# A change to a kernel

A Trainium2 kernel in Tile for eight cores. Each change is traced through the code before it is run; then its result is given, and at the end why.

## The inputs

From the reference program:

~~~python
D_MODEL = 1024
BATCH = 1
SEQ = 1024
DEPTH = 2
N_META = 16
N_MIXERS = 2
N_A_LAYERS = (DEPTH + 1) // 2
N_B_LAYERS = DEPTH // 2
SC_WIDTH = 3
D_RNN = 1280
RG_BLOCKS = 10
RG_BLOCK_DIM = D_RNN // RG_BLOCKS
RG_CONV_WIDTH = 4
RG_C = 8.0
D_FF = 2816
FFN_CONV_WIDTH = 3
RMS_EPS = 1e-6
kernel_name = "hybrid_shortconv_rglru_convffn"
_first_inputs = setup_float32
_narrow_inputs = setup_float32
~~~

The reference program's inputs, by name, type and shape, before any split over the cores:

~~~text
x: bfloat16 [1, 1024, 1024]
meta_tokens: bfloat16 [16, 1024]
norm_mix_g: bfloat16 [2, 1024]
norm_ffn_g: bfloat16 [2, 1024]
final_norm_g: bfloat16 [1024]
sc_w_in: bfloat16 [1, 1024, 3072]
sc_conv_w: bfloat16 [1, 3, 1024]
sc_w_out: bfloat16 [1, 1024, 1024]
rg_w_in: bfloat16 [1, 1024, 2560]
rg_conv_w: bfloat16 [1, 4, 1280]
rg_conv_b: bfloat16 [1, 1280]
rg_w_gate_a: bfloat16 [1, 10, 128, 128]
rg_b_gate_a: bfloat16 [1, 1280]
rg_w_gate_x: bfloat16 [1, 10, 128, 128]
rg_b_gate_x: bfloat16 [1, 1280]
rg_lambda: bfloat16 [1, 1280]
rg_w_out: bfloat16 [1, 1280, 1024]
ffn_w_up: bfloat16 [2, 1024, 5632]
ffn_conv_w: bfloat16 [2, 3, 5632]
ffn_w_down: bfloat16 [2, 2816, 1024]
~~~

## The kernel

This version passes the check below. Parts that the changes do not touch are left out, as marked.

~~~python
import numpy as np
import concourse.bass as bass
from concourse import mybir
from concourse.libnrt import (
    PhysicalAddress,
    get_dma_mask_from_physical,
    logical_to_physical_core_id,
)
from concourse.kernels.custom_comms.operand import DstId, remote_transfer
from concourse.masks import make_identity
BF = mybir.dt.bfloat16
F32 = mybir.dt.float32
I32 = mybir.dt.int32
ACTF = mybir.ActivationFunctionType
OP = mybir.AluOpType
GROUPS = [list(range(8))]
EPS = 1e-6
NT = 272
CH = ((0, 144), (144, 272))
def input_shard_spec():
    return {
        "sc_conv_w": (None, None, "hbm"),
# ... lines 23 to 33 left out
def kernel(tc, ins, outs):
    nc = tc.nc
    x, meta, out = ins["x"], ins["meta_tokens"], outs[0]
    V, S, P, T = nc.vector, nc.scalar, nc.gpsimd, nc.tensor
# ... lines 38 to 55 left out
    with const as cp, wpool as wp, apool as ap, tpool as tp, psum as pp:
        def ps_up(name="pu"):
            return pp.tile([128, 512], F32, tag="up", bufs=5, name=name)
        def ps_dn(name="pd"):
            return pp.tile([128, 512], F32, tag="dn", bufs=2, name=name)
        def ps_st(name="pst"):
            return pp.tile([128, 512], F32, tag="st", bufs=1, name=name)
        recent = []
        def wload(dst, src, after=None):
            inst = nc.sync.dma_start(out=dst, in_=src)
            for dep in ([after] if after is not None else []) + recent[-4:-3]:
                tc.add_manual_dep(
                    inst.ins,
                    dep.ins.name,
                    mybir.DependencyInfo(mybir.DependencyClass.Sync, mybir.DependencyReason.DATA),
                    reason="bounded dma queue",
                )
            recent.append(inst)
        rows = 256
        xt = [ap.tile([128, 1024], BF, tag="o", bufs=2, name=f"x{c}") for c in range(2)]
        mt = ap.tile([32, 1024], BF, tag="hbf", bufs=1, name="mt")
        ctab = cp.tile([128, 20], F32, name="ctab")
        mrow = cp.tile([16, 128], BF, name="mrow")
        prow = cp.tile([68, 128], BF, name="prow")
        frow = [cp.tile([66, 256], BF, name=f"frow{l}") for l in range(2)]
        gfin = cp.tile([128, 1024], BF, name="gfin")
# ... lines 82 to 98 left out
        scin = [wp.tile([128, 8, 3, 256], BF, tag=f"W0_{q}", name=f"scin{q}") for q in range(2)]
# ... lines 100 to 115 left out
        scout = wp.tile([128, 4, 1024], BF, tag="S", name="scout")
# ... lines 117 to 121 left out
        def load_up(l):
            tiles = []
            for q in range(6):
                w = 256 if q < 5 else 128
                t = wp.tile([128, 8, 2, 256], BF, tag="up", bufs=6, name=f"up{l}_{q}")
                for i in range(2):
                    for k in range(2):
# ... lines 129 to 131 left out
                        )
                tiles.append(t)
            return tiles
        def load_dn(l, after=None):
            ts = [wp.tile([128, 6, 1024], BF, tag=f"dn_{q}", name=f"dn{l}_{q}") for q in range(2)]
            for f in range(11):
                wload(ts[f // 6][:, f % 6, :], dn_d[l][:, f, :], after if f == 0 else None)
            return ts
        up0 = load_up(0)
        nc.sync.dma_start(
            out=gfin[:], in_=ins["final_norm_g"][:].unsqueeze(0).broadcast_to([128, 1024])
        )
        dn0 = load_dn(0)
        E = mybir.EngineType
        order = tc.manual_schedule(engines={E.PE, E.DVE, E.Activation, E.Pool})
        order.__enter__()
        ident = cp.tile([128, 128], BF, name="ident")
        make_identity(nc, ident[:])
        ones = cp.tile([128, 128], BF, name="ones")
        onec = cp.tile([128, 1], BF, name="onec")
        half = cp.tile([128, 128], BF, name="half")
        V.memset(ones[:], 1.0)
        V.memset(onec[:], 1.0 / 1024.0)
        V.tensor_scalar(out=half[:], in0=ident[:], scalar1=0.5, scalar2=None, op0=OP.mult)
        e0 = cp.tile([32, 16], BF, name="e0")
        recv = [[cp.tile([128, 8, CH[c][1] - CH[c][0]], BF, name=f"recv{s}_{c}") for c in range(2)] for s in range(2)]
        frecv = [cp.tile([128, 512], BF, name=f"frecv{q}") for q in range(4)]
        ag = cp.tile([128, 8, 10], F32, name="ag")
        for f in frecv:
            P.memset(f[:], 0.0)
        hT = cp.tile([128, 8, NT], BF, name="hT")
        pr = cp.tile([128, 84], F32, name="pr")
        cf = cp.tile([128, 5], F32, name="cf")
        hb = cp.tile([128, 10], F32, name="hb")
        G_MIX, G_FFN, SCW, RGW, RGB, BA, BX, LAM = 0, 16, 32, 44, 64, 69, 74, 79
        pend = []
        fw = [cp.tile([128, 6, 11], F32, name=f"fwsel{l}") for l in range(2)]
        def col(i):
            return pr[:, i : i + 1]
        def x_chunk(c, nm):
            s, e = CH[c]
            o = 16 if c == 0 else 0
            for kk in range(4):
                ps = ps_up("px")
                v = ps[:].rearrange("p (i n) -> p i n", i=2)
                for i in range(2):
                    ks = slice((2 * kk + i) * 128, (2 * kk + i) * 128 + 128)
                    T.matmul(v[:, i, o : o + 128], xt[c][:, ks], ident[:], start=i == 0, stop=c == 1 and i == 1)
                    if c == 0:
                        T.matmul(v[:, i, 0:16], mt[:, ks], e0[:], start=False, stop=i == 1)
                (S.copy if c else V.tensor_copy)(hT[:, 2 * kk : 2 * kk + 2, s:e], v[:, :, 0 : e - s])
                S.activation(nm.sq[:, 2 * kk : 2 * kk + 2, : e - s], v[:, :, 0 : e - s], ACTF.Square)
        def mix_params():
            ps = ps_st("ppm")
            T.matmul(ps[:, 0:16], mrow[:], ident[:16, :16], start=True, stop=True)
            V.tensor_copy(out=pr[:, 0:16], in_=ps[:, 0:16])
        def params():
            ps = ps_dn("ppr")
            T.matmul(ps[:, 0:68], prow[:], ident[:68, :68], start=True, stop=True)
            V.tensor_copy(out=pr[:, 16:84], in_=ps[:, 0:68])
        def ffn_params(l):
            full = cp.tile([128, 132], F32, name=f"fwfull{l}")
            fv = full[:].rearrange("p (q s) -> p q s", s=2)
            ps = ps_dn("pfw")
            for s in range(2):
                T.matmul(ps[:, 66 * s : 66 * s + 66], frow[l][:, s * 128 : s * 128 + 128], ident[:66, :66], start=s == 0, stop=s == 1)
            V.tensor_copy(out=fv, in_=ps[:, 0:132].rearrange("p (s q) -> p q s", s=2))
            sel = fw[l]
            f4 = full[:].rearrange("p (a b j) -> p a b j", b=2, j=11)
            V.tensor_tensor(out=sel[:], in0=f4[:, :, 1, :], in1=f4[:, :, 0, :], op=OP.subtract)
            V.scalar_tensor_tensor(
                out=sel[:], in0=sel[:], scalar=ctab[:, 16:17], in1=f4[:, :, 0, :], op0=OP.mult, op1=OP.add
            )
        sp = cp.tile([128, 5], F32, name="sp")
        def decay_logs():
            S.activation(sp[:], pr[:, LAM : LAM + 5], ACTF.Abs)
            S.activation(sp[:], sp[:], ACTF.Exp, scale=-1.0)
            S.activation(sp[:], sp[:], ACTF.Ln, bias=1.0)
        def decay_params():
            V.tensor_scalar(out=cf[:], in0=pr[:, LAM : LAM + 5], scalar1=-1.0, scalar2=0.0, op0=OP.mult, op1=OP.max)
            V.tensor_scalar(out=hb[:], in0=pr[:, BA : BA + 10], scalar1=0.5, scalar2=None, op0=OP.mult)
            V.tensor_tensor(out=cf[:], in0=cf[:], in1=sp[:], op=OP.add)
            V.tensor_scalar(out=cf[:], in0=cf[:], scalar1=-4.0, scalar2=None, op0=OP.mult)
        def rsqrt_newton(dst, src, n, src2=None):
            xe = tp.tile([128, 2], F32, tag="nx", bufs=2, name="nx")[:, :n]
            t = tp.tile([128, 2], F32, tag="nt", bufs=2, name="nt")[:, :n]
            if src2 is None:
                pend.append(lambda: V.tensor_scalar(out=xe, in0=src, scalar1=EPS, scalar2=None, op0=OP.add))
            else:
                pend.append(lambda: V.scalar_tensor_tensor(out=xe, in0=src, scalar=EPS * 1024.0, in1=src2, op0=OP.add, op1=OP.add))
            pend.append(lambda: V.tensor_scalar(
                out=t.bitcast(I32), in0=xe.bitcast(I32), scalar1=1, scalar2=None, op0=OP.logical_shift_right
            ))
            pend.append(lambda: V.tensor_scalar(
                out=dst.bitcast(I32), in0=t.bitcast(I32), scalar1=-1.0, scalar2=float(0x5F3759DF),
                op0=OP.mult, op1=OP.add,
            ))
            for c3 in (3.0, 12.0):
                if n == 1:
                    pend.append(lambda: V.tensor_scalar(out=t, in0=xe, scalar1=dst, scalar2=dst, op0=OP.mult, op1=OP.mult))
                else:
                    pend.append(lambda: V.tensor_tensor(out=t, in0=dst, in1=dst, op=OP.mult))
                    pend.append(lambda: V.tensor_tensor(out=t, in0=t, in1=xe, op=OP.mult))
                pend.append(lambda c3=c3: V.scalar_tensor_tensor(out=dst, in0=t, scalar=-c3, in1=dst, op0=OP.add, op1=OP.mult))
        def step():
            if pend:
                pend.pop(0)()
        def flush():
            while pend:
                step()
        halo = [None]
        spare = cp.tile([128, 1], F32, name="spare")
        class Norm:
            def __init__(self, c, hal, gcol):
                self.c, self.hal, self.gcol = c, hal, gcol
                self.m = CH[c][1] - CH[c][0]
                self.o = hal
                self.n = self.m + self.o
            def new_squares(self):
                self.sq = ap.tile([128, 8, 144], BF, tag="sq", bufs=1, name="sq")
            def squares(self):
                s, e = CH[self.c]
                n = self.m
                self.new_squares()
                for i in range(2):
                    self.sq_inst = S.activation(self.sq[:, 4 * i : 4 * i + 4, :n], hT[:, 4 * i : 4 * i + 4, s:e], ACTF.Square)
            def scaled(self):
                s, e = CH[self.c]
                self.hg = ap.tile([128, 8, 144], BF, tag="hg", bufs=1, name="hg")
                for k in range(8):
                    P.tensor_scalar(
                        out=self.hg[:, k, : self.m], in0=hT[:, k, s:e], scalar1=col(self.gcol + k), scalar2=1.0,
                        op0=OP.mult, op1=OP.mult,
                    )
            def stats(self):
                c, n, sq = self.c, self.m, self.sq
                st = self.st = ps_st()
                nr = 1 if c else 2
                for k in range(8):
                    T.matmul(st[:, 0:1], sq[:, k, n - 128 : n], onec[:], start=k == 0, stop=k == 7)
# ... lines 272 to 274 left out
                r = tp.tile([128, 2], F32, tag="rstd", bufs=2, name="rstd")
                rsqrt_newton(r[:, :nr], st[:, :nr], nr)
                dg = self.dg = tp.tile([128, 144], BF, tag="dg", bufs=2, name="dg")
                pend.append(lambda: V.tensor_scalar(out=dg[:, n - 128 : n], in0=ident[:], scalar1=r[:, 0:1], scalar2=0.0625, op0=OP.mult, op1=OP.mult))
                if c == 0:
                    pend.append(lambda: V.tensor_scalar(out=dg[:, 0:16], in0=ident[:, 0:16], scalar1=r[:, 1:2], scalar2=0.0625, op0=OP.mult, op1=OP.mult))
            def apply(self):
                c, n, o, hal = self.c, self.m, self.o, self.hal
                flush()
                hn = self.hn = ap.tile([128, 8, 148], BF, tag="hn", bufs=2, name="hn")
                T.matmul(self.st[:, 16 : 16 + n], ones[:], self.dg[:, :n], start=True, stop=True)
                rb = tp.tile([128, 144], BF, tag="rb", bufs=2, name="rb")
                S.copy(rb[:, :n], self.st[:, 16 : 16 + n])
                if c:
                    P.tensor_copy(out=hn[:, :, 0:hal], in_=halo[0][:, :, 0:hal])
                else:
                    P.memset(hn[:, :, 0:hal], 0.0)
                for i in range(2):
                    V.tensor_tensor(
                        out=hn[:, 4 * i : 4 * i + 4, o : o + n], in0=self.hg[:, 4 * i : 4 * i + 4, :n],
                        in1=rb[:, :n].unsqueeze(1).broadcast_to([128, 4, n]), op=OP.mult,
                    )
                if c == 0:
                    halo[0] = tp.tile([128, 8, 4], BF, tag="halo", bufs=2, name="halo")
                    P.tensor_copy(out=halo[0][:, :, 0:hal], in_=hn[:, :, 144 : 144 + hal])
            def all(self):
                self.squares()
                self.scaled()
                self.stats()
                self.apply()
        def center(src, n, w, bias=None):
            hal = len(w) - 1
            acc = tp.tile([128, 144], F32, tag="cacc", bufs=6, name="cacc")
            if bias is None:
                S.activation(acc[:, : n - hal], src[:, hal:n], ACTF.Copy, scale=w[hal])
            else:
                S.activation(acc[:, : n - hal], src[:, hal:n], ACTF.Identity, scale=w[hal], bias=bias)
            return acc
        def tap(dst, acc, src, n, w, sft):
            hal = len(w) - 1
            m = n - hal
            V.scalar_tensor_tensor(
                out=dst[:, :m], in0=src[:, hal - sft : n - sft], scalar=w[hal - sft], in1=acc[:, :m], op0=OP.mult, op1=OP.add
            )
            step()
        def send(cc, sem, src, dst):
            for arm in tc.SwitchCoreId([mybir.EngineType.Pool], n=128):
# ... lines 322 to 334 left out
            cc.wait_inc(sem, 16, acquire=[dst])
        def residual(c, add):
            s, e = CH[c]
            for i in range(2):
                V.tensor_tensor(
                    out=hT[:, 4 * i : 4 * i + 4, s:e], in0=hT[:, 4 * i : 4 * i + 4, s:e],
                    in1=add[:, 4 * i : 4 * i + 4, :], op=OP.add,
                )
        def out_proj(cc, sem, c, acts, wf, rcv, between=None):
            s, e = CH[c]
            n = e - s
            nf = len(acts)
            snd = ap.tile([128, 8, 144], BF, tag="snd", bufs=2, name="snd")
            sv = snd[:].rearrange("p k n -> p (k n)")[:, 0 : 8 * n].rearrange("p (k n) -> p k n", k=8)
            for half_ in range(2):
                if half_ and between is not None:
                    between()
                banks = [ps_dn(), ps_dn()]
                vs = [b[:].rearrange("p (i n) -> p i n", i=2) for b in banks]
                for fs in (range(nf - 2), range(nf - 2, nf)):
                    for q in range(2):
                        for i in range(2):
                            d = 4 * half_ + 2 * q + i
                            for f in fs:
                                T.matmul(vs[q][:, i, :n], wf(f, d), acts[f], start=f == 0 and i == 0, stop=f == nf - 1 and i == 1)
                        if fs[-1] == nf - 1:
                            dd = 4 * half_ + 2 * q
                            S.copy(sv[:, dd : dd + 2, :], vs[q][:, :, :n])
            send(cc, sem, sv, rcv[:])
            return lambda: residual(c, sv), lambda: residual(c, rcv)
        def preload(fn):
            S.activation(spare[:], onec[:], fn)
        def diag(tiles, i):
            return tiles[i // 8][:, i % 8, :]
        def sc_up(nm, acts):
            hn, n, m = nm.hn, nm.n, nm.m
            late = []
            def finish(j, cv, b_sb):
                ps = ps_up()
                for t in range(3):
                    T.matmul(ps[:, :m], diag(sc_diag, 4 * t + j), cv[:, t : t + m], start=t == 0, stop=t == 2)
                a = ap.tile([128, 144], BF, tag=f"act{j}", name=f"act{j}")
                V.tensor_tensor(out=a[:, :m], in0=ps[:, :m], in1=b_sb[:, :m], op=OP.mult)
                step()
                acts.append(a[:, :m])
            for j in range(4):
                w = scin[j // 2]
                cs = slice(j % 2 * 128, j % 2 * 128 + 128)
                def mm(i):
                    ps = ps_up()
                    for k in range(8):
                        T.matmul(ps[:, :n], w[:, k, i, cs], hn[:, k, :n], start=k == 0, stop=k == 7)
                    return ps
                pc, pv, pb = mm(1), mm(2), mm(0)
                c_sb = tp.tile([128, 148], F32, tag="ta", name="c_sb")
                S.copy(c_sb[:, :n], pc[:, :n])
                cv = tp.tile([128, 148], BF, tag="tb", name="cv")
                V.tensor_tensor(out=cv[:, :n], in0=c_sb[:, :n], in1=pv[:, :n], op=OP.mult)
                step()
                b_sb = tp.tile([128, 144], F32, tag="cacc", bufs=6, name="b_sb")
                S.copy(b_sb[:, :m], pb[:, 2:n])
                if late:
                    finish(*late.pop())
                late.append((j, cv, b_sb))
                if j == 3:
                    finish(*late.pop())
                yield
        def ffn_up(nm, l, up, acts):
            hn, n, m = nm.hn, nm.n, nm.m
            late = []
            def silu(yg):
                sg = tp.tile([128, 144], BF, tag="sg", bufs=3, name="sg")
                S.activation(sg[:, :m], yg[:, :m], ACTF.Silu)
                return sg
            def mult(j, sg, yv):
                a = ap.tile([128, 144], BF, tag=f"act{j}", name=f"act{j}")
                V.tensor_tensor(out=a[:, :m], in0=sg[:, :m], in1=yv[:, :m], op=OP.mult)
                acts.append(a[:, :m])
            for j in range(11):
                w = up[j // 2]
                cs = slice(j % 2 * 128, j % 2 * 128 + 128)
                wt = [[fw[l][:, 2 * t + i, j : j + 1] for t in range(3)] for i in range(2)]
                pg, pv = ps_up(), ps_up()
                for i, ps in ((1, pv), (0, pg)):
                    for k in range(8):
                        T.matmul(ps[:, :n], w[:, k, i, cs], hn[:, k, :n], start=k == 0, stop=k == 7)
                av = center(pv, n, wt[1])
                tv = tp.tile([128, 144], F32, tag="tv", bufs=2, name="tv")
                S.activation(tv[:, :m], pv[:, 1 : n - 1], ACTF.Copy, scale=wt[1][1])
                ag_ = center(pg, n, wt[0])
                tap(av, av, pv, n, wt[1], 2)
                tap(ag_, ag_, pg, n, wt[0], 2)
                yv = tp.tile([128, 144], BF, tag="yv", bufs=4, name="yv")
                P.tensor_tensor(out=yv[:, :m], in0=av[:, :m], in1=tv[:, :m], op=OP.add)
                if late:
                    late[-1][1] = silu(late[-1][1])
                if len(late) == 2:
                    mult(*late.pop(0))
                else:
                    step()
                tap(ag_, ag_, pg, n, wt[0], 1)
                late.append([j, ag_, yv])
                if j == 10:
                    late[-1][1] = silu(late[-1][1])
                    while late:
                        mult(*late.pop(0))
                yield
        def drive(gen, ins_):
            for i, _ in enumerate(gen):
                for fn in ins_.get(i, ()):
                    fn()
        def dnw(ts):
            return lambda f, d: ts[f // 6][:, f % 6, d * 128 : d * 128 + 128]
        with tc.collective(
            replica_groups=GROUPS, shared_outs=[r[:] for rr in recv for r in rr] + [ag[:]], sems=7,
        ) as cc:
            V.tensor_scalar(out=e0[:], in0=ident[:32, :16], scalar1=ctab[:32, 18:19], scalar2=None, op0=OP.mult)
            V.scalar_tensor_tensor(out=e0[:], in0=ident[:32, 16:32], scalar=ctab[:32, 19:20], in1=e0[:], op0=OP.mult, op1=OP.add)
            na, nb = Norm(0, 2, G_MIX), Norm(1, 2, G_MIX)
            warm = ps_dn("warm")
            for k in range(33):
                T.matmul(warm[:, 0:128], ones[:], ones[:], start=k == 0, stop=k == 32)
            na.new_squares()
            x_chunk(0, na)
            mix_params()
            na.scaled()
            na.stats()
            flush()
            nb.new_squares()
            x_chunk(1, nb)
            na.apply()
            nb.scaled()
            params()
            sc_diag = [ap.tile([128, 8, 128], BF, tag=f"rg{t}0", bufs=1, name="sc_diag") for t in "ab"]
            for i in range(12):
                V.tensor_scalar(out=diag(sc_diag, i), in0=ident[:], scalar1=col(SCW + i), scalar2=None, op0=OP.mult)
            actA, actB = [], []
            scw = lambda f, d: scout[:, f, d * 128 : d * 128 + 128]
            drive(sc_up(na, actA), {0: [nb.stats], 1: [flush], 2: [nb.apply, decay_logs, lambda: preload(ACTF.Silu)]})
            ffn_params(0)
            ffn_params(1)
            gb = sc_up(nb, actB)
            next(gb)
            ownA, addA = out_proj(cc, cc.sems[0], 0, actA, scw, recv[0][0])
            na = Norm(0, 2, G_FFN)
            ownA()
            decay_params()
            drive(gb, {0: [addA, na.squares, na.scaled], 1: [na.stats, flush]})
            ownB, addB = out_proj(cc, cc.sems[1], 1, actB, scw, recv[0][1])
            na.apply()
            rw = wp.tile([128, 8, 640], BF, tag="W0_0", name="rw")
            gw = wp.tile([128, 8, 640], BF, tag="W0_1", name="gw")
            wa = wp.tile([128, 5, 128], BF, name="wa")
            wx = wp.tile([128, 5, 128], BF, name="wx")
            rgout = wp.tile([128, 5, 1024], BF, tag="S", name="rgout")
# ... lines 490 to 498 left out
            wload(rgout[:, 2:5, :], rgout_d[:, 2:5, :])
            nb = Norm(1, 2, G_FFN)
            actA, actB = [], []
            rg_diag = [ap.tile([128, 16, 128], BF, tag="fo", bufs=1, name="rg_diag"), ap.tile([128, 8, 128], BF, tag="fs", bufs=1, name="rg_diag")]
            def build_diag(i):
                P.tensor_scalar(
                    out=rg_diag[i // 16][:, i % 16, :], in0=ident[:], scalar1=col(RGW + i), scalar2=1.0, op0=OP.mult, op1=OP.mult
                )
            def with_diags(first, ins_):
                for j in range(10):
                    ins_.setdefault(j, []).append(lambda j=j: build_diag(first + j))
                return ins_
            drive(ffn_up(na, 0, up0, actA), with_diags(0, {0: [ownB], 3: [addB, nb.squares, nb.scaled], 5: [nb.stats], 10: [nb.apply]}))
            gb = ffn_up(nb, 0, up0, actB)
            next(gb)
            ownA, addA = out_proj(cc, cc.sems[2], 0, actA, dnw(dn0), recv[1][0])
            na = Norm(0, 3, G_MIX + 8)
            drive(gb, with_diags(10, {0: [ownA], 2: [addA, na.squares, na.scaled], 4: [na.stats], 9: [na.apply]}))
            V.tensor_scalar(out=gfin[:], in0=gfin[:], scalar1=2.0, scalar2=None, op0=OP.mult)
            preload(ACTF.Exp)
            ownB, addB = out_proj(cc, cc.sems[3], 1, actB, dnw(dn0), recv[1][1])
            up1 = load_up(1)
            pub = cp.tile([128, 10], F32, name="pub")
            ssum = cp.tile([128, 2, 5], F32, name="ssum")
            lt = cp.tile([128, 5], F32, name="lt")
            at = [ap.tile([128, 5, 144], F32, tag=f"rga{c}", bufs=1, name="rga") for c in range(2)]
            bt = [ap.tile([128, 5, 144], F32, tag=f"rgb{c}", bufs=1, name="rgb") for c in range(2)]
            thr = ap.tile([128, 5, 144], F32, tag="rgt", bufs=1, name="rgt")
            xx = ap.tile([128, 5, 144], F32, tag="rgx", bufs=1, name="rgx")
            zz_ = ap.tile([128, 5, 144], F32, tag="rgz", bufs=1, name="rgz")
            zz = [zz_, xx]
            sqr = [ap.tile([128, 5, 144], F32, tag="rgs", bufs=1, name="rgs"), thr]
            offload = (0, 2, 4)
            gates = [ap.tile([128, 5, 144], BF, tag=f"gate{c}", bufs=1, name="gate") for c in range(2)]
            pre = ap.tile([128, 5, 16], F32, tag="pre", bufs=1, name="pre")
            def rg_in(nm, j):
                n = nm.n
                ps = ps_up()
                for k in range(8):
                    T.matmul(ps[:, :n], rw[:, k, j * 128 : j * 128 + 128], nm.hn[:, k, :n], start=k == 0, stop=k == 7)
                r = tp.tile([128, 148], BF, tag="tv", bufs=2, name="r")
                V.tensor_copy(out=r[:, :n], in_=ps[:, :n])
                step()
                return r
            def rg_conv(nm, j, r, on_dve):
                m = nm.m
                ps = ps_up()
                for t in range(4):
                    i = 5 * t + j
                    T.matmul(ps[:, :m], rg_diag[i // 16][:, i % 16, :], r[:, t : t + m], start=t == 0, stop=t == 3)
                u = tp.tile([128, 144], BF, tag="rgu", bufs=4, name="rgu")
                if on_dve:
                    V.tensor_scalar(out=u[:, :m], in0=ps[:, :m], scalar1=col(RGB + j), scalar2=None, op0=OP.add)
                else:
                    S.activation(u[:, :m], ps[:, :m], ACTF.Identity, bias=col(RGB + j))
                return u
            def rg_gates(nm, j, u):
                c, m = nm.c, nm.m
                ps = ps_dn()
                T.matmul(ps[:, 0:m], wa[:, j, :], u[:, :m], start=True, stop=False)
                T.matmul(ps[:, 256 : 256 + m], wx[:, j, :], u[:, :m], start=False, stop=True)
                acc = {"accum_out": ssum[:, 1, j : j + 1]} if c else {}
                S.activation(thr[:, j, :m], ps[:, :m], ACTF.Tanh, scale=0.5, bias=hb[:, j : j + 1], **acc)
                thi = tp.tile([128, 144], F32, tag="ta", name="thi")
                S.activation(thi[:, :m], ps[:, 256 : 256 + m], ACTF.Tanh, scale=0.5, bias=hb[:, 5 + j : 6 + j])
                P.tensor_scalar(
                    out=xx[:, j, :m], in0=thr[:, j, :m], scalar1=1.0, scalar2=cf[:, j : j + 1], op0=OP.add, op1=OP.mult
                )
                V.scalar_tensor_tensor(
                    out=bt[c][:, j, :m], in0=thi[:, :m], scalar=1.0, in1=u[:, :m], op0=OP.add, op1=OP.mult
                )
                step()
            def rg_gelu(nm, j):
                m, o = nm.m, nm.o
                ps = ps_up()
                for k in range(8):
                    T.matmul(ps[:, :m], gw[:, k, j * 128 : j * 128 + 128], nm.hn[:, k, o : o + m], start=k == 0, stop=k == 7)
                S.activation(gates[nm.c][:, j, :m], ps[:, :m], ACTF.Gelu_apprx_tanh)
            def rg_decay(nm):
                c, m = nm.c, nm.m
                S.activation(at[c][:, :, :m], xx[:, :, :m], ACTF.Exp)
                S.activation(zz[c][:, :, :m], xx[:, :, :m], ACTF.Tanh, scale=-1.0)
            def rg_decay2(nm):
                c, m = nm.c, nm.m
                V.tensor_tensor(out=sqr[c][:, :, :m], in0=at[c][:, :, :m], in1=at[c][:, :, :m], op=OP.mult)
                V.scalar_tensor_tensor(
                    out=zz[c][:, :, :m], in0=sqr[c][:, :, :m], scalar=1.0, in1=zz[c][:, :, :m], op0=OP.add, op1=OP.mult
                )
            def rg_sum_a():
                V.tensor_reduce(out=ssum[:, 0, :], in_=thr[:, :, 14:144], axis=mybir.AxisListType.X, op=OP.add)
            def rg_mult(nm):
                c, m = nm.c, nm.m
                S.activation(zz[c][:, :, :m], zz[c][:, :, :m], ACTF.Sqrt, scale=0.25)
                if c:
                    for j in range(5):
                        P.tensor_tensor(out=bt[c][:, j, :m], in0=bt[c][:, j, :m], in1=zz[c][:, j, :m], op=OP.mult)
                else:
                    V.tensor_tensor(out=bt[c][:, :, :m], in0=bt[c][:, :, :m], in1=zz[c][:, :, :m], op=OP.mult)
            hs1 = [tp.tile([128, 144], F32, tag=f"hsf{j}", bufs=2, name="hs1") for j in range(5)]
            init0 = cp.tile([128, 5], F32, name="init0")
            def rg_scan_pre():
                for j in range(5):
                    V.tensor_tensor_scan(out=pre[:, j, 0:14], data0=at[0][:, j, 0:14], data1=bt[0][:, j, 0:14], initial=0.0, op0=OP.mult, op1=OP.add)
                V.tensor_scalar(out=init0[:], in0=pre[:, :, 13], scalar1=ctab[:, 18:19], scalar2=None, op0=OP.mult)
            def rg_scan_a():
                for j in range(5):
                    V.tensor_tensor_scan(out=hs1[j][:, 14:144], data0=at[0][:, j, 14:144], data1=bt[0][:, j, 14:144], initial=init0[:, j : j + 1], op0=OP.mult, op1=OP.add)
            def rg_stages(nm, on_dve):
                r, u = {}, {}
                for i in range(7):
                    if i < 5:
                        r[i] = rg_in(nm, i)
                    if 1 <= i < 6:
                        u[i - 1] = rg_conv(nm, i - 1, r[i - 1], i - 1 < on_dve)
                    if i >= 2:
                        rg_gates(nm, i - 2, u[i - 2])
                    yield
            nb = Norm(1, 3, G_MIX + 8)
            ca = cp.tile([128, 5, 9], F32, name="ca")
            cb = cp.tile([128, 5, 9], F32, name="cb")
            cs_ = cp.tile([128, 5, 9], F32, name="cs")
            P.memset(ca[:], 0.0)
            P.memset(cb[:], 0.0)
            drive(rg_stages(na, 0), {0: [ownB], 2: [addB, nb.squares, nb.scaled], 3: [nb.stats, flush], 5: [nb.apply]})
            rg_decay(na)
            dn1 = load_dn(1, nb.sq_inst)
            gb = rg_stages(nb, 1)
            next(gb)
            next(gb)
            rg_sum_a()
            drive(gb, {1: [lambda: rg_decay2(na)]})
            gat4 = [wp.tile([128, 2, 4, 512], BF, tag="W0_0", name="gat0")]
            P.memset(gat4[0][:], 0.0)
            V.scalar_tensor_tensor(out=lt[:], in0=ssum[:, 0, :], scalar=256.0, in1=ssum[:, 1, :], op0=OP.add, op1=OP.add)
            V.tensor_tensor(out=lt[:], in0=lt[:], in1=thr[:, :, 126], op=OP.subtract)
            V.tensor_tensor(out=lt[:], in0=lt[:], in1=thr[:, :, 127], op=OP.subtract)
            V.tensor_tensor(out=lt[:], in0=lt[:], in1=cf[:], op=OP.mult)
            rg_decay(nb)
            S.activation(pub[:, 0:5], lt[:], ACTF.Exp)
            rg_decay2(nb)
            rg_mult(na)
            rg_mult(nb)
            rg_scan_pre()
            rg_scan_a()
            hs2 = ap.tile([128, 5, 128], F32, tag="rgt", bufs=1, name="hs2")
            for j in range(5):
                V.tensor_tensor_scan(out=hs2[:, j, 0:126], data0=at[1][:, j, 0:126], data1=bt[1][:, j, 0:126], initial=hs1[j][:, 143:144], op0=OP.mult, op1=OP.add)
            V.tensor_copy(out=pub[:, 5:10], in_=hs2[:, :, 125])
            inc = cc.remote_dma_broadcast_einops(ag[:], pub[:], remote_sem=cc.sems[6], repeat="R p f -> S p R f")
            cc.wait_inc(cc.sems[6], inc, acquire=[ag[:]])
            for j in range(5):
                rg_gelu(na, j)
            for j in range(5):
                rg_gelu(nb, j)
            preload(ACTF.Silu)
            gat4.append(wp.tile([128, 2, 4, 512], BF, tag="W0_1", name="gat1"))
            gat = [gat4[c][:, h] for c in range(2) for h in range(2)]
            agv = ag[:].rearrange("p r (w j) -> p w j r", w=2)
            msk = ctab[:, 0:8].unsqueeze(1).broadcast_to([128, 5, 8])
            nmsk = ctab[:, 8:16].unsqueeze(1).broadcast_to([128, 5, 8])
            V.tensor_tensor(out=ca[:, :, 1:9], in0=agv[:, 0], in1=nmsk, op=OP.max)
            V.tensor_tensor(out=cb[:, :, 1:9], in0=agv[:, 1], in1=msk, op=OP.mult)
            V.tensor_tensor_scan(
                out=cs_[:].rearrange("p j r -> p (j r)"), data0=ca[:].rearrange("p j r -> p (j r)"),
                data1=cb[:].rearrange("p j r -> p (j r)"), initial=0.0, op0=OP.mult, op1=OP.add,
            )
            V.tensor_tensor(out=init0[:], in0=cs_[:, :, 8], in1=init0[:], op=OP.add)
            last = [init0[:, j : j + 1] for j in range(5)]
            ys = []
            for c in range(2):
                acts = []
                m = CH[c][1] - CH[c][0]
                p0 = 14 if c == 0 else 0
                for j in range(5):
                    hs = tp.tile([128, 144], F32, tag=f"hsf{j}", bufs=2, name="hsf")
                    V.tensor_tensor_scan(out=hs[:, p0:m], data0=at[c][:, j, p0:m], data1=bt[c][:, j, p0:m], initial=last[j], op0=OP.mult, op1=OP.add)
                    last[j] = hs[:, 143:144]
                    a = ap.tile([128, 144], BF, tag=f"act{j}", name=f"act{j}")
                    if c == 0:
                        P.tensor_tensor(out=a[:, :p0], in0=pre[:, j, :p0], in1=gates[c][:, j, :p0], op=OP.mult)
                    eng = P if j in (0, 2) else V
                    eng.tensor_tensor(out=a[:, p0:m], in0=hs[:, p0:m], in1=gates[c][:, j, p0:m], op=OP.mult)
                    acts.append(a[:, :m])
                ys.append(acts)
            rgw = lambda f, d: rgout[:, f, d * 128 : d * 128 + 128]
            ownA, addA = out_proj(cc, cc.sems[4], 0, ys[0], rgw, recv[0][0])
            ownA()
            na, nb = Norm(0, 2, G_FFN + 8), Norm(1, 2, G_FFN + 8)
            def first_norm():
                addA()
                na.squares()
                na.scaled()
            ownB, addB = out_proj(cc, cc.sems[5], 1, ys[1], rgw, recv[0][1], first_norm)
            na.stats()
            flush()
            na.apply()
        actA, actB = [], []
        ins_ = {0: [ownB, addB, nb.squares, nb.scaled], 2: [nb.stats], 7: [nb.apply]}
        for q in range(4):
            ins_.setdefault(3 + q, []).append(lambda q=q: P.memset(gat4[1][:].rearrange("p h g d -> p (h g) d")[:, 2 * q : 2 * q + 2, :], 0.0))
        drive(ffn_up(na, 1, up1, actA), ins_)
        with tc.collective(
            replica_groups=GROUPS, shared_outs=[g[:] for g in gat4] + [f[:] for f in frecv], sems=8, stream="gather"
        ) as cg:
            def half_of(h):
                return slice(512 * h, 512 * h + 512)
            class Final:
                def __init__(self, c, acts):
                    self.c = c
                    t0 = 16 + 128 * c
                    a0 = 16 if c == 0 else 0
                    pf = self.pf = [ps_dn("pf0"), ps_dn("pf1")]
                    fs = ap.tile([128, 1024], BF, tag="fs", bufs=1, name="fs")
                    self.o = ap.tile([128, 1024], BF, tag="o", bufs=2, name="o")
                    self.fo = ap.tile([128, 1024], F32, tag="fo", bufs=1, name="fo")
                    self.ss = tp.tile([128, 2], F32, tag="ss", name="ss")
# ... lines 715 to 742 left out
                def total(self, h):
                    hs = half_of(h)
                    V.tensor_tensor(out=self.fo[:, hs], in0=self.pf[h][:], in1=frecv[2 * self.c + h][:], op=OP.add)
                    S.activation(self.o[:, hs], self.fo[:, hs], ACTF.Square, accum_out=self.ss[:, h : h + 1])
                    if h == 0:
                        P.tensor_tensor(out=self.fo[:, hs], in0=self.fo[:, hs], in1=gfin[:, hs], op=OP.mult)
                def scale(self):
                    rf = tp.tile([128, 1], F32, tag="rf", name="rf")
                    rsqrt_newton(rf[:], self.ss[:, 0:1], 1, self.ss[:, 1:2])
                    h0, h1 = half_of(0), half_of(1)
                    def first():
                        S.activation(self.o[:, h0], self.fo[:, h0], ACTF.Copy, scale=rf[:, 0:1])
                        self.gather(0)
                    def second():
                        V.scalar_tensor_tensor(out=self.o[:, h1], in0=self.fo[:, h1], scalar=rf[:, 0:1], in1=gfin[:, h1], op0=OP.mult, op1=OP.mult)
                        self.gather(1)
                    pend.append(first)
                    pend.append(second)
                def gather(self, h):
                    c = self.c
                    hs = half_of(h)
                    for arm in tc.SwitchCoreId([mybir.EngineType.Pool], n=512):
# ... lines 765 to 767 left out
                        def phys_of(q):
                            return logical_to_physical_core_id(lg % 128 - r + q, par_node, trn_type="TRN2")
                        dst = phys_of(0)
                        p0 = 64 * (r % 2)
                        sem = cg.sems[4 + 2 * c + h]
                        cg.remote_dma_fused(
                            [
                                remote_transfer(
                                    dst_ids=[DstId(rid=arm.pa.rid, pnc=PhysicalAddress.from_phys(dst).pnc)],
                                    dma_engine_mask=get_dma_mask_from_physical(ph, dst),
                                    remote_sem=sem.sem,
                                    src=self.o[p0 : p0 + 64, hs],
                                    dst=gat[2 * c + h][p0 : p0 + 64, r // 2, :],
                                )
                            ]
                        )
                        if r == 0:
                            tot = sum(bin(get_dma_mask_from_physical(phys_of(q), dst)).count("1") for q in range(8))
                            cg.wait_inc(sem, tot, acquire=[gat[2 * c + h][:]])
            gb = ffn_up(nb, 1, up1, actB)
            next(gb)
            fa = Final(0, actA)
            drive(gb, {0: [lambda: fa.total(0)], 1: [lambda: fa.total(1)], 2: [fa.scale]})
            flush()
            fb = Final(1, actB)
            fb.total(1)
            fb.scale()
            flush()
        order.__exit__(None, None, None)
        out_v = out[0].rearrange("(g c p) (h d) -> c h p g d", g=4, c=2, h=2)
# ... lines 798 to 801 left out
~~~

## The check

Each version is built for the chip and then run in the instruction-level simulator with its race detector on. The run must end, and the outputs must be finite and agree with the reference within bounds. A version can fail by a data race, a semaphore race, a deadlock, NaN or inf, wrong values, a read of memory that it has not written, or a refusal by the build. The simulator fills memory that was never written with NaN and refuses most reads of bytes that still belong to an earlier tile. Tile gives a tile its slot at its first write; tiles of one tag take their slots in the order in which the code first writes them, while other ready work may be reordered; a deadlock over slots is found when the kernel is built.

## Change 1, to the kernel above

~~~diff
--- before.py
+++ after.py
@@ -304,7 +304,7 @@
                 self.apply()
         def center(src, n, w, bias=None):
             hal = len(w) - 1
-            acc = tp.tile([128, 144], F32, tag="cacc", bufs=6, name="cacc")
+            acc = tp.tile([128, 144], F32, tag="cacc", bufs=5, name="cacc")
             if bias is None:
                 S.activation(acc[:, : n - hal], src[:, hal:n], ACTF.Copy, scale=w[hal])
             else:
@@ -391,7 +391,7 @@
                 cv = tp.tile([128, 148], BF, tag="tb", name="cv")
                 V.tensor_tensor(out=cv[:, :n], in0=c_sb[:, :n], in1=pv[:, :n], op=OP.mult)
                 step()
-                b_sb = tp.tile([128, 144], F32, tag="cacc", bufs=6, name="b_sb")
+                b_sb = tp.tile([128, 144], F32, tag="cacc", bufs=5, name="b_sb")
                 S.copy(b_sb[:, :m], pb[:, 2:n])
                 if late:
                     finish(*late.pop())
@@ -462,15 +462,17 @@
             flush()
             nb.new_squares()
             x_chunk(1, nb)
+            params()
             na.apply()
+            decay_logs()
+            preload(ACTF.Silu)
             nb.scaled()
-            params()
             sc_diag = [ap.tile([128, 8, 128], BF, tag=f"rg{t}0", bufs=1, name="sc_diag") for t in "ab"]
             for i in range(12):
                 V.tensor_scalar(out=diag(sc_diag, i), in0=ident[:], scalar1=col(SCW + i), scalar2=None, op0=OP.mult)
             actA, actB = [], []
             scw = lambda f, d: scout[:, f, d * 128 : d * 128 + 128]
-            drive(sc_up(na, actA), {0: [nb.stats], 1: [flush], 2: [nb.apply, decay_logs, lambda: preload(ACTF.Silu)]})
+            drive(sc_up(na, actA), {0: [nb.stats], 1: [flush], 2: [nb.apply]})
             ffn_params(0)
             ffn_params(1)
             gb = sc_up(nb, actB)
@@ -508,7 +510,7 @@
                 for j in range(10):
                     ins_.setdefault(j, []).append(lambda j=j: build_diag(first + j))
                 return ins_
-            drive(ffn_up(na, 0, up0, actA), with_diags(0, {0: [ownB], 3: [addB, nb.squares, nb.scaled], 5: [nb.stats], 10: [nb.apply]}))
+            drive(ffn_up(na, 0, up0, actA), with_diags(0, {0: [ownB], 3: [addB, nb.squares, nb.scaled], 5: [nb.stats], 9: [nb.apply]}))
             gb = ffn_up(nb, 0, up0, actB)
             next(gb)
             ownA, addA = out_proj(cc, cc.sems[2], 0, actA, dnw(dn0), recv[1][0])
@@ -530,7 +532,6 @@
             sqr = [ap.tile([128, 5, 144], F32, tag="rgs", bufs=1, name="rgs"), thr]
             offload = (0, 2, 4)
             gates = [ap.tile([128, 5, 144], BF, tag=f"gate{c}", bufs=1, name="gate") for c in range(2)]
-            pre = ap.tile([128, 5, 16], F32, tag="pre", bufs=1, name="pre")
             def rg_in(nm, j):
                 n = nm.n
                 ps = ps_up()
@@ -546,7 +547,7 @@
                 for t in range(4):
                     i = 5 * t + j
                     T.matmul(ps[:, :m], rg_diag[i // 16][:, i % 16, :], r[:, t : t + m], start=t == 0, stop=t == 3)
-                u = tp.tile([128, 144], BF, tag="rgu", bufs=4, name="rgu")
+                u = tp.tile([128, 144], BF, tag="rgu", bufs=6, name="rgu")
                 if on_dve:
                     V.tensor_scalar(out=u[:, :m], in0=ps[:, :m], scalar1=col(RGB + j), scalar2=None, op0=OP.add)
                 else:
@@ -559,15 +560,14 @@
                 T.matmul(ps[:, 256 : 256 + m], wx[:, j, :], u[:, :m], start=False, stop=True)
                 acc = {"accum_out": ssum[:, 1, j : j + 1]} if c else {}
                 S.activation(thr[:, j, :m], ps[:, :m], ACTF.Tanh, scale=0.5, bias=hb[:, j : j + 1], **acc)
-                thi = tp.tile([128, 144], F32, tag="ta", name="thi")
-                S.activation(thi[:, :m], ps[:, 256 : 256 + m], ACTF.Tanh, scale=0.5, bias=hb[:, 5 + j : 6 + j])
+                S.activation(bt[c][:, j, :m], ps[:, 256 : 256 + m], ACTF.Tanh, scale=0.5, bias=hb[:, 5 + j : 6 + j])
                 P.tensor_scalar(
                     out=xx[:, j, :m], in0=thr[:, j, :m], scalar1=1.0, scalar2=cf[:, j : j + 1], op0=OP.add, op1=OP.mult
                 )
+            def rg_gated(nm, j, u):
                 V.scalar_tensor_tensor(
-                    out=bt[c][:, j, :m], in0=thi[:, :m], scalar=1.0, in1=u[:, :m], op0=OP.add, op1=OP.mult
+                    out=bt[nm.c][:, j, : nm.m], in0=bt[nm.c][:, j, : nm.m], scalar=1.0, in1=u[:, : nm.m], op0=OP.add, op1=OP.mult
                 )
-                step()
             def rg_gelu(nm, j):
                 m, o = nm.m, nm.o
                 ps = ps_up()
@@ -589,44 +589,38 @@
             def rg_mult(nm):
                 c, m = nm.c, nm.m
                 S.activation(zz[c][:, :, :m], zz[c][:, :, :m], ACTF.Sqrt, scale=0.25)
-                if c:
-                    for j in range(5):
-                        P.tensor_tensor(out=bt[c][:, j, :m], in0=bt[c][:, j, :m], in1=zz[c][:, j, :m], op=OP.mult)
-                else:
-                    V.tensor_tensor(out=bt[c][:, :, :m], in0=bt[c][:, :, :m], in1=zz[c][:, :, :m], op=OP.mult)
-            hs1 = [tp.tile([128, 144], F32, tag=f"hsf{j}", bufs=2, name="hs1") for j in range(5)]
-            init0 = cp.tile([128, 5], F32, name="init0")
-            def rg_scan_pre():
                 for j in range(5):
-                    V.tensor_tensor_scan(out=pre[:, j, 0:14], data0=at[0][:, j, 0:14], data1=bt[0][:, j, 0:14], initial=0.0, op0=OP.mult, op1=OP.add)
-                V.tensor_scalar(out=init0[:], in0=pre[:, :, 13], scalar1=ctab[:, 18:19], scalar2=None, op0=OP.mult)
+                    P.tensor_tensor(out=bt[c][:, j, :m], in0=bt[c][:, j, :m], in1=zz[c][:, j, :m], op=OP.mult)
+            hs1_ = []
+            def rg_lead():
+                V.tensor_scalar(out=bt[0][:, :, 0:14], in0=bt[0][:, :, 0:14], scalar1=ctab[:, 18:19], scalar2=None, op0=OP.mult)
             def rg_scan_a():
                 for j in range(5):
-                    V.tensor_tensor_scan(out=hs1[j][:, 14:144], data0=at[0][:, j, 14:144], data1=bt[0][:, j, 14:144], initial=init0[:, j : j + 1], op0=OP.mult, op1=OP.add)
+                    V.tensor_tensor_scan(out=hs1_[0][:, j, :], data0=at[0][:, j, :], data1=bt[0][:, j, :], initial=0.0, op0=OP.mult, op1=OP.add)
             def rg_stages(nm, on_dve):
                 r, u = {}, {}
-                for i in range(7):
+                for i in range(8):
                     if i < 5:
                         r[i] = rg_in(nm, i)
                     if 1 <= i < 6:
                         u[i - 1] = rg_conv(nm, i - 1, r[i - 1], i - 1 < on_dve)
-                    if i >= 2:
-                        rg_gates(nm, i - 2, u[i - 2])
+                    if i >= 3:
+                        rg_gates(nm, i - 3, u[i - 3])
                     yield
-            nb = Norm(1, 3, G_MIX + 8)
+                for j in range(5):
+                    rg_gated(nm, j, u[j])
+            init0 = cp.tile([128, 5], F32, name="init0")
             ca = cp.tile([128, 5, 9], F32, name="ca")
             cb = cp.tile([128, 5, 9], F32, name="cb")
             cs_ = cp.tile([128, 5, 9], F32, name="cs")
             P.memset(ca[:], 0.0)
             P.memset(cb[:], 0.0)
-            drive(rg_stages(na, 0), {0: [ownB], 2: [addB, nb.squares, nb.scaled], 3: [nb.stats, flush], 5: [nb.apply]})
+            nb = Norm(1, 3, G_MIX + 8)
+            drive(rg_stages(na, 0), {0: [ownB], 2: [addB, nb.squares, nb.scaled], 4: [nb.stats, flush], 6: [nb.apply]})
+            rg_lead()
             rg_decay(na)
             dn1 = load_dn(1, nb.sq_inst)
-            gb = rg_stages(nb, 1)
-            next(gb)
-            next(gb)
-            rg_sum_a()
-            drive(gb, {1: [lambda: rg_decay2(na)]})
+            drive(rg_stages(nb, 3), {2: [rg_sum_a], 4: [lambda: rg_decay2(na)]})
             gat4 = [wp.tile([128, 2, 4, 512], BF, tag="W0_0", name="gat0")]
             P.memset(gat4[0][:], 0.0)
             V.scalar_tensor_tensor(out=lt[:], in0=ssum[:, 0, :], scalar=256.0, in1=ssum[:, 1, :], op0=OP.add, op1=OP.add)
@@ -637,12 +631,14 @@
             S.activation(pub[:, 0:5], lt[:], ACTF.Exp)
             rg_decay2(nb)
             rg_mult(na)
-            rg_mult(nb)
-            rg_scan_pre()
+            S.activation(xx[:, :, :128], xx[:, :, :128], ACTF.Sqrt, scale=0.25)
+            hs1_.append(ap.tile([128, 5, 144], F32, tag="rgs", bufs=1, name="hs1"))
+            hs1 = hs1_[0]
             rg_scan_a()
+            V.tensor_tensor(out=bt[1][:, :, :128], in0=bt[1][:, :, :128], in1=xx[:, :, :128], op=OP.mult)
             hs2 = ap.tile([128, 5, 128], F32, tag="rgt", bufs=1, name="hs2")
             for j in range(5):
-                V.tensor_tensor_scan(out=hs2[:, j, 0:126], data0=at[1][:, j, 0:126], data1=bt[1][:, j, 0:126], initial=hs1[j][:, 143:144], op0=OP.mult, op1=OP.add)
+                V.tensor_tensor_scan(out=hs2[:, j, 0:126], data0=at[1][:, j, 0:126], data1=bt[1][:, j, 0:126], initial=hs1[:, j, 143:144], op0=OP.mult, op1=OP.add)
             V.tensor_copy(out=pub[:, 5:10], in_=hs2[:, :, 125])
             inc = cc.remote_dma_broadcast_einops(ag[:], pub[:], remote_sem=cc.sems[6], repeat="R p f -> S p R f")
             cc.wait_inc(cc.sems[6], inc, acquire=[ag[:]])
@@ -662,7 +658,7 @@
                 out=cs_[:].rearrange("p j r -> p (j r)"), data0=ca[:].rearrange("p j r -> p (j r)"),
                 data1=cb[:].rearrange("p j r -> p (j r)"), initial=0.0, op0=OP.mult, op1=OP.add,
             )
-            V.tensor_tensor(out=init0[:], in0=cs_[:, :, 8], in1=init0[:], op=OP.add)
+            V.tensor_tensor(out=init0[:], in0=cs_[:, :, 8], in1=hs1[:, :, 13], op=OP.add)
             last = [init0[:, j : j + 1] for j in range(5)]
             ys = []
             for c in range(2):
@@ -675,7 +671,7 @@
                     last[j] = hs[:, 143:144]
                     a = ap.tile([128, 144], BF, tag=f"act{j}", name=f"act{j}")
                     if c == 0:
-                        P.tensor_tensor(out=a[:, :p0], in0=pre[:, j, :p0], in1=gates[c][:, j, :p0], op=OP.mult)
+                        P.tensor_tensor(out=a[:, :p0], in0=hs1[:, j, :p0], in1=gates[c][:, j, :p0], op=OP.mult)
                     eng = P if j in (0, 2) else V
                     eng.tensor_tensor(out=a[:, p0:m], in0=hs[:, p0:m], in1=gates[c][:, j, p0:m], op=OP.mult)
                     acts.append(a[:, :m])
~~~

### Trace

**Step 1. The hunks in order.**
- `center` and `b_sb`: tag `cacc` goes from 6 to 5 slots.
- Opening: `params()` moves ahead of `na.apply()`, and `decay_logs` and `preload(ACTF.Silu)` move out of the first drive to just after it. This touches `pr`, `sp`, `spare` and one `dn` bank.
- First FFN: `nb.apply` moves from index 10 to 9.
- `pre` is deleted. Tag `rgu` goes from 4 to 6 slots.
- `rg_gates`: the second Tanh writes `bt[c]` instead of `thi`; the multiply by `u` moves to `rg_gated`; one `step()` goes.
- `rg_mult` multiplies on Pool only. `rg_scan_pre` goes, `rg_lead` comes, and `rg_scan_a` covers all 144 columns.
- `rg_stages` has 8 trips, gates lag by 3, and a tail runs `rg_gated`. Drive indices move.
- `hs1` becomes one `[128, 5, 144]` tile of tag `rgs`. Chunk 1's multiply is inlined on Vector.
- `init0` and the first 14 outputs read `hs1`.

**Step 2. Are five `cacc` slots enough?**
In `ffn_up`, trip j writes `av` (tile 2j) and `ag_` (tile 2j+1).
- Five tiles before tile 2j is tile 2j−5, which is `ag_` of j−3. Its last reader is `silu(late[-1][1])` in trip j−2.
- Five tiles before tile 2j+1 is tile 2j−4, which is `av` of j−2. Its last reader is the `yv` add in trip j−2.

At j=3 these are `ag_` of 0, consumed in trip 1, and `av` of 1. At j=10 they are `ag_` of 7 and `av` of 8. Every release precedes the new write in program order. In `sc_up` there is one `b_sb` per trip, read by `finish` one trip later, so two are live.

**Step 3. Does the moved `decay_logs` read what is written?**
It reads `pr[:, LAM : LAM + 5]`, columns 79 to 83. `V.tensor_copy(out=pr[:, 16:84], ...)` in `params` writes them, and `params()` now stands two lines earlier. `sc_diag` columns 32 to 43 come from the same copy, still earlier than the loop. The `dn` bank for `ppr` is the second after `warm`, so both slots fit. `na.apply` calls `flush()`, and `pend` was already emptied after `na.stats()`. `decay_params` still follows the write of `sp`. The load of `prow` is among left-out lines, but the base reads the same tile.

**Step 4. Can `nb.apply` run after trip 9 of the first FFN?**
`nb.scaled` is at 3 and `nb.stats` at 5; `apply` flushes the remaining reciprocal-root operations, so `dg` exists. Its halo comes from `na.apply`, long before. `hn` has two slots: `na.hn` is still read in trip 10, and the other belonged to the short-conv `nb`, whose readers ended with the earlier `drive(gb, ...)`. Nothing waits on trip 10, so no slot cycle.

**Step 5. Do the `rg_stages` indices line up?**
- i=0: `rg_in` 0.
- i=3: `rg_in` 3, conv 2, gates 0 with `u[0]`, made at i=1.
- i=5: conv 4, gates 2.
- i=7: gates 4 only.

Each gate reads an existing `u`. After i=7 `drive` asks for one more item, so the tail `for j in range(5): rg_gated(...)` runs before the generator ends. For chunk 0 that precedes `rg_lead()`. Tag `tv` keeps two `r` tiles: `r[i]` follows `r[i-2]`, read by conv in trip i−1.

**Step 6. Do the longer-lived `u` tiles block `rgu`?**
Chunk 0 holds u0 to u4 until its tail. Chunk 1's first `u` takes the sixth slot and the next four take slots freed by chunk 0's `rg_gated`, all earlier in the code. At most five are live within a chunk. Space: `rgu` grows by 2 × 288 bytes, `cacc` shrinks by 576, and `pre` frees 320.

**Step 7. Is the shared `thr` overwritten before its sum is read?**
`rg_gates(nb, 0)` runs at i=3 and writes `thr`. `{2: [rg_sum_a], ...}` runs after trip 2, so the sum over `thr[:, :, 14:144]` sees chunk 0. `xx` is likewise shared: `rg_decay(na)` reads it before chunk 1 starts. `rg_decay2(na)` at index 4 uses `rgs`, `zz_` and `at[0]`, none of which chunk 1's gates touch. The `lt` operations read `thr` columns 126 and 127 before `rg_decay2(nb)` uses `thr` as `sqr[1]`.

**Step 8. Does the in-place `bt` keep the value?**
Scalar writes Tanh of the second half-bank to `bt[c][:, j, :m]`; Vector then computes (bt + 1) · u, formerly (thi + 1) · u. Both intermediates are F32. Operands are SBUF tiles starting at partition 0, so the Trainium skill's VectorE page, which warns of two SBUF inputs in different quadrants, is not engaged.

**Step 9. Does scaling the first 14 columns change the recurrence?**
Formerly `pre` scanned 0 to 13 from 0, and `init0` was `pre[:, :, 13]` times `ctab[:, 18:19]`. The scan is linear in its second input, so scaling `bt[0][:, :, 0:14]` gives the same value at column 13, and continuing to 14 equals starting there from `init0`. The later multiply by `zz` commutes. Column 13 of `hs1` then stands for the old `init0` in `in1=hs1[:, :, 13]`.

A real difference remains: the outputs of columns 0 to 13 were unscaled `pre` and are now scaled. Does anything need the unscaled ones? `e0` uses column 18 to select the first 16 rows of `mt` and column 19 the other 16, which points to a 1/0 selector for the core that holds the meta tokens. With 1 nothing changes. With 0, these columns are a recomputed lead-in whose old recurrence started at zero and was already not the true one. The following FFN has a halo of 2, so column 16 needs columns 14 and 15, which come from `hs[:, p0:m]` with the corrected `init0`. `Final` starts at `a0 = 16`. Zeros in `a` leave the residual finite. The mask load is left out.

**Step 10. Is `hs1` fully written and safely placed?**
Tag `rgs` has one slot, first held by `sqr[0]`, last used in `rg_decay2(na)`. `hs1_.append(...)` precedes `rg_scan_a()`, which writes all 144 columns from `at[0]` and `bt[0]`, both written with m=144. Readers take columns 143, 13 and 0 to 13. No later printed tile uses `rgs`. `hs2` follows `thr` in `rgt`, whose last read is in `rg_decay2(nb)`. The `hsf` tiles of the last loop are two per j in two slots.

**Step 11. Chunk 1's inlined multiply and Pool's legality.**
`S.activation(xx..., ACTF.Sqrt, scale=0.25)` works on `zz[1]`, which is `xx`, after `rg_decay2(nb)`. Vector multiplies it into `bt[1]` before the `hs2` scan. Pool's multiply for chunk 0 has only SBUF operands; the PSUM page's ban on GpSimd is respected. The Pool-to-Vector order on `bt[0]` is a tracked tile dependency.

**Step 12. Norm placement in the RG drive.**
`nb` is defined before the drive that names it. `addB` and squares run at 2, stats and flush at 4, apply at 6. `load_dn(1, nb.sq_inst)` follows. The `step()` removed from `rg_gates` matters to nothing, since `flush` empties `pend` at 4. `nb.hn` takes the slot of the finished FFN's `nb.hn`; no use of `nb.hn` precedes index 6.

**Step 13. Forecast.**
No fault emerged. The riskiest new access is the read of `hs1[:, j, :p0]` as output for the lead-in columns; `a0 = 16` and the FFN's halo of two close it. Next is `thr`, closed by `{2: [rg_sum_a], ...}`. A pass is expected.

Verdict before the run: it passes the check (chance of passing: 89 in 100).

### Result

The version passed the check.

## Why change 1 passed

A near version read memory that it had not written, or went out of bounds:

~~~text
concourse.bass_interp.WorkerFailure: Worker process crashed during simulation: 1 (exit code 1), 2 (exit code 1), 4 (exit code 1), 8 (exit code 1)
Worker 1 raised RuntimeError: Attempt to read data for sbuf tensor r_2723 (id: 313) accessed memory that's potentially conflicting with
- r_2601 (line 540, id: 300)
(The other workers' errors are in this exception's `raised`, and on stderr.)
~~~

From that version to this one:

~~~diff
--- before.py
+++ after.py
@@ -616,4 +616,5 @@
             P.memset(ca[:], 0.0)
             P.memset(cb[:], 0.0)
+            nb = Norm(1, 3, G_MIX + 8)
             drive(rg_stages(na, 0), {0: [ownB], 2: [addB, nb.squares, nb.scaled], 4: [nb.stats, flush], 6: [nb.apply]})
             rg_lead()
~~~

The change was most fragile where `nb` is rebound. The RG-LRU drive passes `nb.squares`, `nb.scaled`, `nb.stats` and `nb.apply`, and `rg_stages(nb, 3)` follows. The line `nb = Norm(1, 3, G_MIX + 8)` just above makes these the four-tap norm: m = 128, `hal` = 3, n = 131. Then `rg_in` writes `r[:, :n]`, columns 0 to 130, and `rg_conv` reads `r[:, t : t + m]` for t = 0 to 3, the last being columns 3 to 130. Every column read is written.

The near version lacks that line, so `nb` is still `Norm(1, 2, G_FFN)` from the FFN. Then n = 130, `rg_in` writes columns 0 to 129, and t = 3 reads column 130. Tag `tv` has two slots; chunk 0's `r` tiles wrote 147 columns there, so column 130 of a reused slot still belongs to an earlier `r`. That agrees with the message: a read of `r_2723` conflicts with `r_2601`. That these are chunk 1's and chunk 0's tiles is likely; the message gives names, ids and a line, but no chunk.

The deciding rule, no read of an earlier tile's bytes, is the simulator's. On a chip (not run) column 130 would presumably be stale, and `G_FFN` would be the wrong gain in any case.

The trace in hindsight. Step 12 decided it, but only by order: "`nb` is defined before the drive that names it". It never asked which `hal` that object carries, so the width match of 131 written against columns up to 130 read went untested; an earlier `nb` exists too, so a missing line would not have been a name error. Recounted and right: the five `cacc` slots in step 2, the six `rgu` slots in step 6, the `hn` slots in steps 4 and 12. Step 9 rested on left-out lines for the mask in `ctab`, which it said. The pass settles its doubt about the scaled lead-in outputs for this check's inputs, and the slot questions as far as the build goes.

To carry over. When a change moves the line that rebinds a name already bound to an older object, find which object each later use gets, and compare the width it writes with the farthest column its readers take.
